# A change to a kernel

A Trainium2 kernel in Tile. Each change is traced through the code before it is run; then its result is given, and at the end why.

## The inputs

From the reference program:

~~~python
D_MODEL = 1024
BATCH = 1
SEQ = 1024
DEPTH = 1
DEC_BATCH = 8
DEC_SEQ = 1
PAST_LEN = 2048
PAGE_SIZE = 128
N_HEADS = 8
D_NOPE = 64
D_ROPE = 32
D_V = 64
Q_RANK = 384
KV_RANK = 256
ROPE_THETA = 10000.0
SM_SCALE = (D_NOPE + D_ROPE) ** -0.5
Q_BLOCK = 128
D_POOL = 512
POOL_WINDOWS = (2, 4, 8, 16)
N_POOL_GROUPS = len(POOL_WINDOWS)
POOL_GROUP = D_POOL // N_POOL_GROUPS
POOL_OUT_GROUP = D_MODEL // N_POOL_GROUPS
POOL_STATE = max(POOL_WINDOWS) - 1
D_FF = ((8 * D_MODEL // 3 + 255) // 256) * 256
IN_COLS = Q_RANK + KV_RANK + D_ROPE + D_POOL + 2 * D_MODEL
EPS = 1e-6
kernel_name = "mla_pool_parallel_gated_adaln_step"
_drawn_inputs = setup_inputs
def setup_inputs(seed: int = 0) -> dict:
    key = jax.random.key(seed)
    ks = iter(jax.random.split(key, 40))
    f32 = jnp.float32
    def nrm(shape, scale):
        return jax.random.normal(next(ks), shape, f32) * scale
    def gain(n):
        return 1.0 + 0.05 * jax.random.normal(next(ks), (DEPTH, n), f32)
    n_pages = PAST_LEN // PAGE_SIZE
    n_phys = (5 * DEC_BATCH * n_pages) // 4
    perm = jax.random.permutation(next(ks), n_phys)[: DEC_BATCH * n_pages]
    page_table = perm.reshape(DEC_BATCH, n_pages).astype(jnp.int32)
    return {
        "x_prompt": nrm((BATCH, SEQ, D_MODEL), 1.0),
        "x_sample": nrm((DEC_BATCH, DEC_SEQ, D_MODEL), 1.0),
        "cache_kv_latent": nrm((DEPTH, n_phys, PAGE_SIZE, KV_RANK), 1.0),
        "cache_k_rope": nrm((DEPTH, n_phys, PAGE_SIZE, D_ROPE), 1.0),
        "state_pool": nrm((DEPTH, DEC_BATCH, POOL_STATE, D_POOL), 1.0),
        "page_table": page_table,
        "c_prompt": nrm((BATCH, D_MODEL), 1.0),
        "c_sample": nrm((DEC_BATCH, D_MODEL), 1.0),
        "w_ada": nrm((DEPTH, D_MODEL, 6 * D_MODEL), D_MODEL ** -0.5),
        "b_ada": nrm((DEPTH, 6 * D_MODEL), 0.02),
        "g_norm1": gain(D_MODEL),
        "w_in": nrm((DEPTH, D_MODEL, IN_COLS), D_MODEL ** -0.5),
        "g_q_lat": gain(Q_RANK),
        "w_uq": nrm((DEPTH, Q_RANK, N_HEADS, D_NOPE + D_ROPE), Q_RANK ** -0.5),
        "g_kv_lat": gain(KV_RANK),
        "g_q_nope": gain(D_NOPE),
        "g_q_rope": gain(D_ROPE),
        "g_k_nope": gain(D_NOPE),
        "g_k_rope": gain(D_ROPE),
        "w_uk": nrm((DEPTH, KV_RANK, N_HEADS, D_NOPE), KV_RANK ** -0.5),
        "w_uv": nrm((DEPTH, KV_RANK, N_HEADS, D_V), KV_RANK ** -0.5),
        "w_attn_o": nrm((DEPTH, N_HEADS, D_V, D_MODEL), (N_HEADS * D_V) ** -0.5),
        "w_pool": nrm((DEPTH, N_POOL_GROUPS, POOL_GROUP, POOL_OUT_GROUP), POOL_GROUP ** -0.5),
        "s_pool": gain(D_MODEL),
        "w_out": nrm((DEPTH, D_MODEL, D_MODEL), D_MODEL ** -0.5),
        "g_norm2": gain(D_MODEL),
        "w_gu": nrm((DEPTH, D_MODEL, 2 * D_FF), D_MODEL ** -0.5),
        "w_down": nrm((DEPTH, D_FF, D_MODEL), D_FF ** -0.5),
    }
def setup_inputs(seed=0):
    import zlib
    import numpy as np
    out = dict(_drawn_inputs(seed))
    spreads = {}
    factors = {'cache_kv_latent': 4.802,
     'cache_k_rope': 8.0,
     'g_q_lat': 8.0,
     'g_q_nope': 8.0,
     'g_q_rope': 8.0,
     'g_k_nope': 8.0,
     's_pool': 3.064}
    for name, (base, spread) in spreads.items():
        noise = np.random.default_rng([zlib.crc32(name.encode()), seed]).standard_normal(out[name].shape)
        drawn = base * np.exp(spread * noise) if base else spread * noise
        out[name] = __import__('jax').numpy.asarray(drawn.astype(out[name].dtype))
    for name, factor in factors.items():
        out[name] = (out[name] * factor).astype(out[name].dtype)
    return out
~~~

## The kernel

This version passes the check below. Parts that the changes do not touch are left out, as marked.

~~~python
import numpy as np
from contextlib import ExitStack
import concourse.bacc as bacc
import concourse.bass as bass
import concourse.tile as tile
from concourse import mybir
from concourse.bass_utils import run_bass_kernel_spmd
F32 = mybir.dt.float32
F32R = mybir.dt.float32r
I32 = mybir.dt.int32
AF = mybir.ActivationFunctionType
ALU = mybir.AluOpType
AX = mybir.AxisListType
PSUM = bass.MemoryType.PSUM
DRAM = bass.MemoryType.DRAM
P = 128
DM = 1024
S = 1024
NB = 8
T = S + NB
C3 = T // 3
NCH = 3
H = 8
DN = 64
DR = 32
DH = DN + DR
QR = 384
KR = 256
NNAT = QR + KR + DR
DP = 512
FF = 2816
NF = FF // P
PAST = 2048
PG = 128
NPG = PAST // PG
NPHYS = 5 * NB * NPG // 4
EPS = 1e-6
# ... lines 38 to 44 stand in the diff
MB = max(BATCHES)
HB = 2
WNB = 3
# ... lines 48 to 61 stand in the diff
TKP, RPP, RPK = 1, 0, 0
PGB, LNB = 3, 4
PGN, RN = 2, 3
def _mm3(nc, out, sh, sl, mh, ml, first, last):
    nc.tensor.matmul(out, sh, mh, start=first, stop=False)
    nc.tensor.matmul(out, sh, ml, start=False, stop=False)
    nc.tensor.matmul(out, sl, mh, start=False, stop=last)
class _Urgent:
    def __init__(self, tc, mark):
        self.tc, self.mark = tc, mark
# ... lines 72 to 75 left out
class _K:
    def __init__(self, tc, I, O):
        self.tc, self.nc, self.I, self.O = tc, tc.nc, I, O
        self.ada_late = None
    def hi(self, eng, dst, src):
        nc = self.nc
        if eng == "a":
            nc.scalar.activation(dst, src, AF.Copy)
        elif eng == "p":
            nc.gpsimd.tensor_scalar(dst, src, 1.0, 0.0, ALU.mult, ALU.add)
        else:
            nc.vector.tensor_copy(dst, src)
    def split(self, dh, dl, src, eng="a", leng="v"):
        self.hi(eng, dh, src)
        e = self.nc.vector if leng == "v" else self.nc.gpsimd
        e.tensor_tensor(dl, src, dh.bitcast(F32), op=ALU.subtract)
    def weights(self, pool, src, kt, width, tag, eng="a", bufs=2, hbufs=None):
        nc = self.nc
        raw = pool.tile([P, kt, width], F32, name=tag + "_raw", tag=tag + "_raw", bufs=bufs)
        nc.sync.dma_start(raw, src)
        wh = pool.tile([P, kt, width], F32R, name=tag + "_hi", tag=tag + "_hi", bufs=hbufs or bufs)
        wl = pool.tile([P, kt, width], F32R, name=tag + "_lo", tag=tag + "_lo", bufs=hbufs or bufs)
        self.split(wh, wl, raw, eng)
        return wh, wl
    def dma(self, dst, src):
        with _Urgent(self.tc, self.mark):
            self.nc.sync.dma_start(dst, src)
    def gate_weights(self, src, head=None):
        w = self.wts[self.nraw % 2].tile([P, 8, P], F32, name="wraw")
        self.nraw += 1
        x = self.nc.sync.dma_start(w, src)
# ... lines 107 to 112 left out
    def ada_unit(self, i, pool, psp, ptag, g=None, dst=None):
        nc, I = self.nc, self.I
# ... lines 115 to 117 left out
        acc = psp.tile([P, 512], F32, name="ada_ps", tag=ptag)
        for kt in range(8):
# ... lines 120 to 123 left out
        self.ada_late = lambda: self.ada_sum(i, pool, acc, g, dst)
    def ada_pair(self, kt, pool, psp, hp):
        nc, I = self.nc, self.I
        acc = psp.tile([P, 512], F32, name="ada1", tag="tp")
        for n, i in enumerate((kt, 8 + kt)):
            if n:
                w = pool.tile([P, 8, P], F32, name="wada", bufs=WADA)
            else:
                w = hp.tile([P, T], F32, name=f"w{kt}", tag=f"hh{kt}")[:, :DM].rearrange("p (k m) -> p k m", k=8)
# ... lines 133 to 138 left out
        nc.scalar.activation(e, acc[:, 0:2 * P].rearrange("p (n c) -> p n c", n=2), AF.Copy)
        for n in range(2):
            nc.tensor.matmul(acc[:, 2 * P + 9 * n:2 * P + 9 * n + 9], e[:, n], self.esel, start=True, stop=True)
        acc = acc[:, 2 * P:2 * P + 18].rearrange("p (n c) -> p n c", n=2)
        nc.vector.tensor_tensor(self.mod[:, kt:kt + 9:8, :], acc,
                                self.bada[:, kt:kt + 9:8].unsqueeze(2).to_broadcast([P, 2, 9]), op=ALU.add)
        nc.vector.tensor_scalar(self.a1[:, kt], self.mod[:, 8 + kt], 1.0, self.gvec[:, 0, kt:kt + 1], ALU.add, ALU.mult)
# ... lines 146 to 150 left out
    def ada_sum(self, i, pool, acc, g, dst):
        nc = self.nc
        e = pool.tile([P, P], F32, name="ada_e", tag="ada_e", bufs=2)
        nc.scalar.activation(e, acc[:, 0:P], AF.Copy)
        nc.tensor.matmul(acc[:, P:P + 9], e, self.esel, start=True, stop=True)
        nc.vector.tensor_scalar(self.mod[:, i, :], acc[:, P:P + 9], self.bada[:, i:i + 1], None, ALU.add)
        if g is not None:
            nc.vector.tensor_scalar(dst, self.mod[:, i, :], 1.0, g, ALU.add, ALU.mult)
    def rope(self, eng, out, x, cc, ss, tmp, heads):
        cb = cc if heads is None else cc.unsqueeze(1).to_broadcast([P, heads, DR])
        if heads is None:
            s0, s1 = ss[:, 0:16], ss[:, 16:32]
        else:
            s0 = ss[:, 0:16].unsqueeze(1).to_broadcast([P, heads, 16])
            s1 = ss[:, 16:32].unsqueeze(1).to_broadcast([P, heads, 16])
        eng.tensor_tensor(tmp[..., 0:16], x[..., 16:32], s0, op=ALU.mult)
        eng.tensor_tensor(tmp[..., 16:32], x[..., 0:16], s1, op=ALU.mult)
        eng.tensor_tensor(out, x, cb, op=ALU.mult)
        eng.tensor_tensor(out, out, tmp, op=ALU.add)
    def build(self):
        tc, nc, I, O = self.tc, self.nc, self.I, self.O
        with ExitStack() as ctx:
            const = ctx.enter_context(tc.tile_pool(name="const", bufs=1))
            dram = ctx.enter_context(tc.tile_pool(name="dram", bufs=1, space=DRAM))
            self.dram = dram
# ... lines 176 to 182 left out
            self.eps = const.tile([P, 1], F32, name="eps")
            nc.vector.memset(self.eps, EPS)
            self.sT = const.tile([P, 8, 32], F32, name="sT")
            nc.vector.memset(self.sT, 0.0)
            nc.scalar.activation(self.sT[:, :, 0:9], cT, AF.Silu)
            self.mod = const.tile([P, 48, 9], F32, name="mod")
            self.a1 = const.tile([P, 8, 9], F32, name="a1")
            self.a2 = const.tile([P, 8, 9], F32, name="a2")
            self.ones = const.tile([P, P], F32, name="ones")
            nc.vector.memset(self.ones, 1.0)
            self.sga_d = dram.tile([8, P, T], F32, name="sga_d")
            self.gB_d = dram.tile([8, P, T], F32, name="gB_d")
# ... lines 195 to 199 left out
            self.o_d = dram.tile([4, P, T], F32, name="o_d")
            with ExitStack() as c:
                hp = c.enter_context(tc.tile_pool(name="hp", bufs=1, side="right"))
# ... lines 203 to 211 left out
    def front(self, hp, outer):
        tc, nc, I, O = self.tc, self.nc, self.I, self.O
        xs = [hp.tile([P, T], F32, name=f"x{kt}", tag=f"hl{kt}") for kt in range(8)]
        with ExitStack() as c:
            pst = c.enter_context(tc.tile_pool(name="ps1t", bufs=2, space=PSUM))
            self.ps = c.enter_context(tc.tile_pool(name="ps1", bufs=6, space=PSUM))
# ... lines 218 to 226 left out
            with tc.tile_pool(name="xp", bufs=1) as xp:
                tot = xp.tile([P, T], F32, name="rstd")
                for kt in range(8):
# ... lines 230 to 235 left out
                    else:
                        sq = xp.tile([P, T], F32, name="sq", bufs=2)
# ... lines 238 to 240 left out
                for kt in range(8):
                    self.ada_pair(kt, xp, pst, hp)
                    raw = xp.tile([P, NNAT], F32, name="wnraw", bufs=WNB)
# ... lines 244 to 246 left out
                sp = self.ps.tile([P, 16], F32, name="n1", tag="mm")
# ... lines 248 to 250 left out
                rs = xp.tile([P, 9], F32, name="rs1")
# ... lines 252 to 256 left out
                for i in range(NCH):
                    rb = self.ps.tile([P, 512], F32, name="rb", tag="mm")
                    c0, n = i * 512, min(512, T - i * 512)
# ... lines 260 to 270 left out
                for kt in range(8):
                    h, sh = xp.tile([P, S], F32, name="h", bufs=HB), self.mod[:, kt, 8:9]
                    nc.vector.scalar_tensor_tensor(h, xs[kt][:, NB:], self.a1[:, kt, 8:9], rstd[:, NB:], op0=ALU.mult,
                                                   op1=ALU.mult)
                    hh = hp.tile([P, T], F32R, name="hh", tag=f"hh{kt}")
                    hl = hp.tile([P, T], F32R, name="hl", tag=f"hl{kt}")
# ... lines 277 to 297 left out
                for k in range(3):
                    raw = xp.tile([P, 768], F32, name="wqraw", tag="wada", bufs=WADA)
                    nc.sync.dma_start(raw, I["w_uq"][k * P:(k + 1) * P])
                    self.split(wqh[:, k], wql[:, k], raw, "a", "p")
                for i, nm in enumerate(("w_uk", "w_uv")):
                    for k in range(2):
                        raw = xp.tile([P, 512], F32, name="wkraw", tag="wada", bufs=WADA)
                        nc.sync.dma_start(raw, I[nm][k * P:(k + 1) * P])
                        self.split(wkh[:, i, k], wkl[:, i, k], raw, "a", "p")
            self.wts = [outer.enter_context(tc.tile_pool(name="wtp0", bufs=1, side="right"))]
            self.natural(c, pst, gains, tabs, first, wqh, wql, wkh, wkl)
    def pair(self):
        return [self.ps.tile([P, 512], F32, name=n, tag="mm") for n in ("pa", "pb")]
    def latents(self, tt, pa, pb, kt):
        cols = slice(0, P) if tt == 8 else slice(NB + tt * P, NB + (tt + 1) * P)
        for w0, w1, acc in ((0, 384, pa[:, :384]), (384, 672, pb[:, :288])):
# ... lines 314 to 316 left out
        nc, I = self.nc, self.I
# ... lines 318 to 333 left out
    def natural(self, c, pst, gains, tabs, first, wqh, wql, wkh, wkl):
        tc, nc, I, O = self.tc, self.nc, self.I, self.O
        sm = c.enter_context(tc.tile_pool(name="qsm", bufs=4))
        npool = c.enter_context(tc.tile_pool(name="nat", bufs=2))
        wk = c.enter_context(tc.tile_pool(name="qwk", bufs=2))
        gql, gkv = gains[:, 0:384], gains[:, 384:640]
        gqk, (ccq, ssq_t, cck, ssk_t) = tabs
        def norms(tt, pa, pb):
# ... lines 342 to 347 left out
            rs = sm.tile([P, 3], F32, name="rs")
# ... lines 349 to 367 left out
        def heads(tt, ql, ck, kr):
# ... lines 369 to 383 left out
            sq = wk.tile([P, H, DH], F32, name="sqq", tag="junk", bufs=1)
# ... lines 385 to 439 left out
        for _ in range(n):
# ... lines 441 to 444 left out
        self.wts.append(c.enter_context(tc.tile_pool(name="wtp1", bufs=1, side="right")))
        wt = c.enter_context(tc.tile_pool(name="wtp", bufs=2, side="right"))
        self.nraw = self.nproj = 0
        gp = c.enter_context(tc.tile_pool(name="gp", bufs=1, side="right"))
        ev = c.enter_context(tc.tile_pool(name="ev", bufs=1, side="right"))
        ps = c.enter_context(tc.tile_pool(name="psg", bufs=2, space=PSUM))
        return gp, wt, ev, ps
    def proj(self, wpool, ps, src, tag="wt", head=None):
# ... lines 453 to 460 left out
            acc = ps.tile([P, 512], F32, name="pj", tag="pj")[:, :C3]
# ... lines 462 to 465 left out
        tc, nc, I, O = self.tc, self.nc, self.I, self.O
# ... lines 467 to 513 left out
            st = ev.tile([P, NB], F32, name="st")
# ... lines 515 to 526 left out
                    pb = ps.tile([P, 512], F32, name="pj", tag="pj")[:, :C3]
# ... lines 528 to 552 left out
    def attention(self):
        tc, nc, I, O = self.tc, self.nc, self.I, self.O
        with ExitStack() as c:
            wk = c.enter_context(tc.tile_pool(name="awk", bufs=2))
            sm = c.enter_context(tc.tile_pool(name="asm", bufs=4))
            c.enter_context(tc.tile_pool(name="gap", bufs=1)).tile([P, GAP], F32, name="gap") if GAP else None
# ... lines 559 to 565 left out
            def prep(h):
# ... lines 567 to 569 left out
                for n, c0 in enumerate((0, DH)):
                    for q4 in range(2):
# ... lines 572 to 574 left out
                        cs = slice(q4 * 512, q4 * 512 + 512)
# ... lines 576 to 579 left out
            def scores(h, G):
                qh, ql, kh, kl, v = heads[h]
                pn = wk.tile([P, 2, S], F32, name="pn")
                for i in range(2):
# ... lines 584 to 597 left out
                    two = len(scs) == 2
# ... lines 599 to 607 left out
            def values(h, G, pn):
# ... lines 609 to 636 left out
                last = None
                for kp in range(G + 1):
# ... lines 639 to 641 left out
                    last = cur
                mult(G, *last)
                ot = wk.tile([DN, 256], F32, name="ot")
# ... lines 645 to 661 left out
    def decode(self):
        tc, nc, I = self.tc, self.nc, self.I
        with ExitStack() as c:
            self.ap = c.enter_context(tc.tile_pool(name="dp", bufs=1))
            self.pg = c.enter_context(tc.tile_pool(name="dpg", bufs=2))
            self.sm = c.enter_context(tc.tile_pool(name="dsm", bufs=2))
            self.ak = c.enter_context(tc.tile_pool(name="dk", bufs=1))
            self.wk = c.enter_context(tc.tile_pool(name="dwk", bufs=2))
            self.psk = c.enter_context(tc.tile_pool(name="psk", bufs=3, space=PSUM))
            self.ps = c.enter_context(tc.tile_pool(name="psd", bufs=2, space=PSUM))
# ... lines 672 to 679 left out
            for n, g in enumerate(groups):
# ... lines 681 to 688 left out
                if n in lasts:
# ... lines 690 to 693 left out
                    left = [x for x in lasts if x > n]
# ... lines 695 to 698 left out
    def decode_setup(self):
        nc, I = self.nc, self.I
        ap, wk, sm, ps = self.ap, self.wk, self.sm, self.ps
# ... lines 702 to 711 left out
        raws = []
        for k in range(2):
            raw = self.wk.tile([P, 512], F32, name="wuraw", tag="dsq")
# ... lines 715 to 775 left out
    def load_pages(self, dst, src, regs):
        for i, r in enumerate(regs):
            self.page_dmas.append(self.nc.sync.dma_start(dst[:, i], src[bass.ds(r, 1)].rearrange("o p c -> p (o c)")))
    def page_group(self, b, t4):
        nc, I = self.nc, self.I
        wk, sm, ps, ap = self.wk, self.sm, self.ps, self.ap
        if t4 == 0:
            c0 = 520 if b % 2 else 256
            for w, q in ((self.wuh, self.qah), (self.wul, self.qal)):
                nc.scalar.activation(w[:, :, c0:c0 + H], q[:, b].bitcast(F32), AF.Copy)
# ... lines 786 to 792 left out
        self.group_dmas.append(None)
# ... lines 794 to 796 left out
        self.hi(KCE, kc, pg[:, :, KR:288])
        lat = []
        for i in range(0, 4, 2):
            lh = wk.tile([P, 2, KR], F32R, name="lh", bufs=4)
            ll = wk.tile([P, 2, KR], F32R, name="ll", bufs=4)
            self.split(lh, ll, pg[:, i:i + 2, 0:KR], "a", LATL[i // 2])
            lat.append((lh, ll))
        return (b, t4, kc, lat, self.nr, self.ssq)
    def group_scores(self, b, t4, kc, lat, nr, ssq):
        nc, wk, ps = self.nc, self.wk, self.ps
        j = b - self.first_of[b]
        def turn():
# ... lines 809 to 811 left out
            nc.scalar.activation(krT, tk[:, :P], AF.Copy)
            self.turned.append((krT, b, nr, j, t4))
        c0, ck, cq = (264, 0, 256) if b % 2 else (256, H, 0)
        for i in range(4):
# ... lines 816 to 821 left out
            sq = wk.tile([P, 2, 4, DN], F32, name="dsq")
            for half, (m0, n, o) in enumerate(((0, 256, 0), (c0, 264, ck))):
                kn = self.psk.tile([P, 512], F32, name="kn", tag="kn")
                for k in range(2):
                    s = slice(k * P, (k + 1) * P)
                    _mm3(nc, kn[:, :n], lh[:, i % 2, s], ll[:, i % 2, s], self.wuh[:, k, m0:m0 + n],
                         self.wul[:, k, m0:m0 + n], k == 0, k == 1)
                nc.scalar.activation(sq[:, half].rearrange("p h d -> p (h d)"), kn[:, o:o + 256], AF.Square)
            nc.scalar.activation(nr[:, 0, j, t], kn[:, cq:cq + H], AF.Copy)
            nc.vector.tensor_reduce(ssq[:, j, t], sq.rearrange("p a h d -> p (a h) d"), axis=AX.X, op=ALU.add)
# ... lines 832 to 838 left out
    def decode_batch(self, f, m, nr, ssq):
        nc, I = self.nc, self.I
        wk, sm, ps, ap = self.wk, self.sm, self.ps, self.ap
        self.ropes(0)
        ssq, nr = ssq[:, :m], nr[:, :, :m]
        nc.scalar.activation(ssq, ssq, AF.Sqrt, scale=1.0 / DN, bias=self.eps)
        nc.vector.reciprocal(ssq, ssq)
        S = ap.tile([P, MB, NPG + 1, H], F32, name="S")[:, :m]
# ... lines 847 to 850 left out
        nc.vector.tensor_tensor(body, body, nr[:, 1], op=ALU.add)
# ... lines 852 to 863 left out
        nc.vector.tensor_tensor(S, S, mb[:, :C].rearrange("p (a b) -> p a b", b=H).unsqueeze(2).to_broadcast(
            [P, m, NPG + 1, H]), op=ALU.subtract)
        p = S
        nc.scalar.activation(p, S, AF.Exp, scale=SM)
        acc = self.psa.tile([P, 512], F32, name="dacc", tag="da")
        W = KR + 1
        regs = []
        def rnd(t):
            ln = self.pg.tile([P, MB, W], F32, name="ln", bufs=LNB)
# ... lines 873 to 877 left out
            for j in range(m):
                nc.tensor.matmul(acc[32 * j:32 * j + 8, :W], p[:, j, t], ln[:, j], start=(t == 0), stop=False,
                                 tile_position=(0, 32 * j))
        def last():
            for j in range(m):
                ls = sm.tile([1, W], F32, name="lats", bufs=1)
                nc.vector.memset(ls[:, KR:W], 1.0)
                nc.sync.dma_start(ls[:, 0:KR], self.lat_s_d[f + j:f + j + 1])
                nc.tensor.matmul(acc[32 * j:32 * j + 8, :W], p[0:1, j, NPG], ls, start=False,
# ... lines 887 to 889 left out
            for j in range(m):
                rr = sm.tile([NB, 1], F32, name="drr")
                nc.vector.reciprocal(rr, acc[32 * j:32 * j + 8, KR:W])
# ... lines 893 to 897 left out
        return [(lambda t=t: rnd(t)) for t in range(NPG)] + [last]
    def decode_out(self):
        nc, I, ps, wk = self.nc, self.I, self.ps, self.wk
        wuv = self.pg.tile([P, 2, 512], F32, name="wuv", tag="pg", bufs=PGB)
        nc.sync.dma_start(wuv, I["w_uv"].rearrange("(k p) c -> p k c", p=P))
        o = ps.tile([P, 4, NB], F32, name="dout", tag="d")
        for h in range(H):
            r0 = (h % 2) * DN
            for k in range(2):
                nc.tensor.matmul(o[r0:r0 + DN, h // 2], wuv[:, k, h * DN:(h + 1) * DN], self.oL[:, k, :, h],
                                 start=(k == 0), stop=(k == 1), tile_position=(0, r0))
# ... lines 909 to 981 stand in the diff
            onesr = xw.tile([P, P], F32R, name="onesr", bufs=1)
# ... lines 983 to 1086 stand in the diff
    pos = np.concatenate([np.arange(S), np.full(P, PAST)]).astype(f)
    ang = (pos[:, None] * inv[None, :]).astype(f)
    tab = np.concatenate([np.cos(ang), np.sin(ang)], 1).astype(f)
    ropet = np.ascontiguousarray(tab.reshape(9, P, DR).transpose(1, 0, 2))
    esel = np.zeros((4, 32, 9), f)
    esel[:, np.arange(9), np.arange(9)] = 1
    icnt = np.zeros((4, 16), f)
    for g, w in enumerate(WINDOWS):
        icnt[g] = f(1.0) / np.minimum(np.arange(16) + 1, w).astype(f)
    icnt = np.ascontiguousarray(np.broadcast_to(icnt, (P, 4, 16)))
# ... lines 1097 to 1102 left out
def _layout(inp):
# ... lines 1104 to 1106 left out
    vec = lambda v: v.reshape(-1, P).T
# ... lines 1108 to 1111 left out
    d = {
        "xT": x.T.reshape(8, P, T),
        "cT": cc.T.reshape(8, P, 9).transpose(1, 0, 2),
# ... lines 1115 to 1126 left out
        "wo_t": _coltiles(a["w_attn_o"][0].reshape(H * DN, DM)),
        "wout_t": _coltiles(a["w_out"][0]),
        "wgu_t": _coltiles(a["w_gu"][0]),
        "wdn_t": _coltiles(a["w_down"][0]),
        "ptab": np.stack([a["page_table"].reshape(-1), np.concatenate(
            [a["page_table"][sum(BATCHES[:i]):sum(BATCHES[:i]) + n].T.reshape(-1) for i, n in enumerate(BATCHES)])])[None],
# ... lines 1133 to 1137 left out
_OUT = {
    "yT": [8, P, T],
# ... lines 1140 to 1146 left out
def _program(arrays):
    nc = bacc.Bacc("TRN2", target_bir_lowering=False, num_devices=1)
    I = {k: nc.dram_tensor(k, v.shape, mybir.dt.from_np(v.dtype), kind="ExternalInput").ap() for k, v in arrays.items()}
    O = {k: nc.dram_tensor("o_" + k, s, F32, kind="ExternalOutput").ap() for k, s in _OUT.items()}
    with tile.TileContext(nc, schedule_with_timeline_sim=True) as tc:
        _K(tc, I, O).build()
    return nc
def kernel(**inputs):
    arrays = _layout(inputs)
    nc = _program(arrays)
    res = run_bass_kernel_spmd(nc, [arrays], core_ids=[0]).results[0]
    o = {k: np.asarray(res["o_" + k]) for k in _OUT}
    y = o["yT"].reshape(DM, T).T
    return (np.ascontiguousarray(y[NB:])[None],
# ... lines 1161 to 1163 left out
            np.ascontiguousarray(o["ps_p"].reshape(DP, 15).T)[None, None],
# ... lines 1165 to 1167 left out
~~~

## The check

Each version is built for the chip and then run in the instruction-level simulator with its race detector on. The run must end, and the outputs must be finite and agree with the reference within bounds. A version can fail by a data race, a semaphore race, a deadlock, NaN or inf, wrong values, a read of memory that it has not written, or a refusal by the build. The simulator fills memory that was never written with NaN and refuses most reads of bytes that still belong to an earlier tile. Tile gives a tile its slot at its first write; tiles of one tag take their slots in the order in which the code first writes them, while other ready work may be reordered; a deadlock over slots is found when the kernel is built. The race detector takes semaphore waits and drains, with what follows from them, as order. Queue order serves between TensorE's matmuls and transposes, except in the row-tile case below; on another engine it does not order a compute instruction's write after an earlier compute instruction's read, whatever the distance. It also counts as data races, when nothing orders them, two engines on one PSUM bank and 32-partition quadrant, reads included; two matmuls from different row tiles of one tiling mode into one bank and quadrant; and two Pool instructions in which different Q7 cores both read or both write the same 16 partitions, the cores being counted from each operand's start partition. A wait on an engine's compute instruction covers its earlier compute instructions. Most reads of SBUF or PSUM bytes last written under another tensor's name are refused, padding included.

## Change 1, to the kernel above

~~~diff
--- before.py
+++ after.py
@@ -38,7 +38,9 @@
 SM = float(DH) ** -0.5
 WINDOWS = (2, 4, 8, 16)
 NEG = -1.0e30
-FPARTS = (6, 6, 5, 5)
+PARTS = (4, 4, 3)
+T2 = T // 2
+HC = T // 4
 PUMP = (0,)
 APUMP = (1,)
 BATCHES = (3, 3, 2)
@@ -48,14 +50,12 @@
 WADA = 5
 LATL = "vv"
 GWL = 'p'
-MTB = 4
 ADA = (0, 1, 1, 0)
 ORD = 2
 VL = "p"
 HOLD = (None,) * 20
 GAP = 0
-WOE = 'vppvppvp'
-FIN = ()
+WOE = 'pvppvppv'
 PLW = (4, 8)
 DLE = 'v'
 KCE = 'p'
@@ -909,73 +909,75 @@
         os = self.sm.tile([P, 4, NB], F32, name="dos")
         nc.vector.tensor_copy(os, o)
         nc.sync.dma_start(self.o_d[:, :, 0:NB].rearrange("a p c -> p a c"), os)
-    def gated_add(self, dst, acc, gt, j, res, i, pool):
-        nc = self.nc
-        s0 = NB if i == 0 else 0
-        nc.vector.scalar_tensor_tensor(dst[:, s0:], acc[:, s0:], gt[:, j, 8:9], res[:, s0:], op0=ALU.mult, op1=ALU.add)
-        if s0:
-            t = pool.tile([P, NB], F32, name="gas")
-            nc.vector.tensor_tensor(t, acc[:, :NB], gt[:, j, 0:8], op=ALU.mult)
-            nc.vector.tensor_tensor(dst[:, :NB], t, res[:, :NB], op=ALU.add)
     def back(self, c):
         tc, nc, I, O = self.tc, self.nc, self.I, self.O
-        pm = c.enter_context(tc.tile_pool(name="pm", bufs=2, space=PSUM))
-        ps = c.enter_context(tc.tile_pool(name="psb", bufs=6, space=PSUM))
-        mp = c.enter_context(tc.tile_pool(name="mp", bufs=1, side="right"))
-        xo = c.enter_context(tc.tile_pool(name="xo", bufs=1, side="right"))
+        M = c.enter_context(tc.tile_pool(name="M", bufs=1, side="right"))
         W = c.enter_context(tc.tile_pool(name="W", bufs=1))
-        fw = c.enter_context(tc.tile_pool(name="fw", bufs=2))
-        slot = lambda i, name: W.tile([P, T], F32R, name=name, tag=f"s{i}")
-        h2 = []
+        fw = c.enter_context(tc.tile_pool(name="fw", bufs=3))
+        sp = c.enter_context(tc.tile_pool(name="sp", bufs=1))
+        self.M, self.W, self.fw, self.sp = M, W, fw, sp
+        self.x1_d = self.dram.tile([8, P, T], F32, name="x1_d")
+        self.act_d = self.dram.tile([NF, P, T], F32, name="act_d")
+        m = lambda tag, name, dt=F32: M.tile([P, T2], dt, name=name, tag=tag)
+        self.m = m
+        seg = lambda ap, i: ap.rearrange("p (h n) -> p h n", h=2)[:, :, i * HC:(i + 1) * HC]
+        self.seg = seg
+        two = lambda t: t.rearrange("p (h n) -> p h n", h=2)
         with ExitStack() as r:
-            ev = r.enter_context(tc.tile_pool(name="evm", bufs=2, side="right"))
-            os = [xo.tile([P, 8, C3], F32R, name=f"o_{i}", tag=f"x{i}") for i in range(NCH)]
-            wlh = ev.tile([P, 8, P], F32R, name="wlh", bufs=1)
-            wll = ev.tile([P, 8, P], F32R, name="wll", bufs=1)
-            early = [mp.tile([P, C3], F32, name="ot", tag=t) for t in [f"{a}2_{j}" for j in (7, 6, 5, 4, 3) for a in ("ah", "al")][:9]]
-            tiles = lambda name, t: [[mp.tile([P, C3], F32, name=name, tag=f"{t}{i}_{j}") for j in range(8)]
-                                     for i in range(NCH)]
-            sa, part = tiles("sa2", "ah"), tiles("part", "al")
-            mh, ml = [[], [], []], [[], [], []]
+            pm = r.enter_context(tc.tile_pool(name="pm", bufs=2, space=PSUM))
+            ps = r.enter_context(tc.tile_pool(name="psb", bufs=3, space=PSUM))
+            xo = r.enter_context(tc.tile_pool(name="xo", bufs=1))
+            xw = r.enter_context(tc.tile_pool(name="xw", bufs=2))
+            os = [[None] * 4, [None] * 4]
+            six = [[m(f"c{i}_{8 + j}", "six") for j in range(8)] for i in range(2)]
+            wl = [[m(f"c1_{24 + 2 * n + q}", "wl", F32R) for q in range(2)] for n in range(2)]
+            sa, gb = [{}, {}], [{}, {}]
+            mh, ml = [[], []], [[], []]
             def heads(k, i):
-                ot = ev.tile([P, C3], F32, name="ot3") if k == 3 else early[k * NCH + i]
-                nc.sync.dma_start(ot, self.o_d[k][:, i * C3:(i + 1) * C3])
-                self.split(os[i][:, k], os[i][:, 4 + k], ot, "a")
-            def gated(i, j, acc):
-                t = ev.tile([P, C3], F32, name="mt", bufs=MTB)
-                nc.vector.scalar_tensor_tensor(t, sa[i][j], 1.0, acc, op0=ALU.add, op1=ALU.mult)
-                return t
+                ot = m(f"c1_{22 + i}" if k == 3 else f"c1_{16 + 2 * k + i}", "ot")
+                nc.sync.dma_start(two(ot), seg(self.o_d[k], i))
+                os[i][k] = [m(f"c0_{24 + 2 * i + n}" if k == 3 else f"c{i}_{2 * k + n}", "os", F32R) for n in range(2)]
+                self.split(*os[i][k], ot, "a")
+            def gates_in(i, j):
+                sa[i][j] = xo.tile([P, T2], F32, name="sa2", tag=f"x{j}") if i else m(f"c1_{16 + j}", "sa2")
+                gb[i][j] = m(f"c0_{16 + j}", "gb2")
+                nc.sync.dma_start(two(sa[i][j]), seg(self.sga_d[j], i))
+                nc.sync.dma_start(two(gb[i][j]), seg(self.gB_d[j], i))
             def rest(i, j):
                 if j == 0:
                     heads(3, i)
-                acc = pm.tile([P, 512], F32, name="pm", tag="pm")[:, :C3]
-                _mm3(nc, acc, wlh[:, j], wll[:, j], os[i][:, 3], os[i][:, 7], True, True)
-                t = gated(i, j, acc)
-                (nc.vector if i == 0 and j in FIN else nc.gpsimd).tensor_tensor(t, part[i][j], t, op=ALU.add)
-                mh[i].append(mp.tile([P, C3], F32R, name="mh", tag=f"ah{i}_{j}"))
-                ml[i].append(mp.tile([P, C3], F32R, name="ml", tag=f"al{i}_{j}"))
+                t = sp.tile([P, T2], F32, name="mt", tag=f"s{j % 4}")
+                for h in range(2):
+                    cs = slice(h * HC, (h + 1) * HC)
+                    acc = pm.tile([P, 512], F32, name="pm", tag="pm")[:, :HC]
+                    w = [z[j // 4].rearrange("p (j n) -> p j n", n=T2 // 4)[:, j % 4, :P] for z in wl]
+                    _mm3(nc, acc, *w, os[i][3][0][:, cs], os[i][3][1][:, cs], True, True)
+                    nc.vector.tensor_tensor(t[:, cs], acc, six[i][j][:, cs], op=ALU.add)
+                nc.vector.scalar_tensor_tensor(t, sa[i][j], 1.0, t, op0=ALU.add, op1=ALU.mult)
+                nc.gpsimd.tensor_tensor(t, gb[i][j], t, op=ALU.add)
+                mh[i].append(m(f"c{i}_{j}", "mh", F32R))
+                ml[i].append(m(f"c{i}_{8 + j}", "ml", F32R))
                 self.split(mh[i][j], ml[i][j], t, "a")
-            with tc.tile_pool(name="wtm", bufs=2, side="right") as wt:
-                for k in range(3):
-                    for i in range(NCH):
-                        heads(k, i)
-                for j in range(8):
-                    raw = wt.tile([P, 4, P], F32, name="wo_raw")
-                    nc.sync.dma_start(raw, I["wo_t"][j])
-                    wh = wt.tile([P, 3, P], F32R, name="wo_hi")
-                    wl = wt.tile([P, 3, P], F32R, name="wo_lo")
-                    self.split(wh, wl, raw[:, 0:3], "a")
-                    self.split(wlh[:, j], wll[:, j], raw[:, 3], "a")
-                    for i in range(NCH):
-                        cs = slice(i * C3, (i + 1) * C3)
-                        nc.sync.dma_start(sa[i][j], self.sga_d[j][:, cs])
-                        nc.sync.dma_start(part[i][j], self.gB_d[j][:, cs])
-                        acc = pm.tile([P, 512], F32, name="pm", tag="pm")[:, :C3]
+            for k in range(3):
+                for i in range(2):
+                    heads(k, i)
+            for j in range(8):
+                raw = m(f"c0_{16 + j % 3}", "wo_raw")[:, :512].rearrange("p (k m) -> p k m", k=4)
+                nc.sync.dma_start(raw, I["wo_t"][j])
+                wh, wlo = (m(f"c0_{19 + 2 * (j % 2) + n}", "wo", F32R)[:, :384].rearrange("p (k m) -> p k m", k=3)
+                           for n in range(2))
+                self.split(wh, wlo, raw[:, 0:3], "a")
+                w = [z[j // 4].rearrange("p (j n) -> p j n", n=T2 // 4)[:, j % 4, :P] for z in wl]
+                self.split(*w, raw[:, 3], "a")
+                for i in range(2):
+                    for h in range(2):
+                        cs = slice(h * HC, (h + 1) * HC)
+                        acc = pm.tile([P, 512], F32, name="pm", tag="pm")[:, :HC]
                         for k in range(3):
-                            _mm3(nc, acc, wh[:, k], wl[:, k], os[i][:, k], os[i][:, 4 + k], k == 0, k == 2)
-                        t = gated(i, j, acc)
-                        nc.gpsimd.tensor_tensor(part[i][j], part[i][j], t, op=ALU.add)
-            xw = r.enter_context(tc.tile_pool(name="xw", bufs=2))
+                            _mm3(nc, acc, wh[:, k], wlo[:, k], os[i][k][0][:, cs], os[i][k][1][:, cs], k == 0, k == 2)
+                        nc.scalar.activation(six[i][j][:, cs], acc, AF.Copy)
+            for j in range(8):
+                gates_in(0, j)
             gt1, gt2 = self.mod[:, 16:24, :], self.mod[:, 40:48, :]
             sh2 = self.mod[:, 24:32, :]
             nc.vector.tensor_scalar(gt1, gt1, 0.5, None, ALU.mult)
@@ -983,104 +985,238 @@
             nc.scalar.activation(onesr, self.ones, AF.Copy)
             for j in range(8):
                 rest(0, j)
-            wo, x1 = [], []
-            for i in range(NCH):
-                cs = slice(i * C3, (i + 1) * C3)
-                st = ps.tile([P, 512], F32, name="st2", tag="mm")[:, :C3]
-                x1.append(xo.tile([P, 8, C3], F32, name=f"x1_{i}", tag=f"x{i}"))
+            self.comb = []
+            for i in range(2):
+                st = ps.tile([P, 2, 512], F32, name="st2", tag="mm")[:, :, :HC]
+                x1 = [xo.tile([P, T2], F32, name="x1b", tag=f"x{j}") if i else m(f"c1_{16 + j}", "x1a")
+                      for j in range(8)]
                 sqs = []
                 def stat(j):
-                    nc.tensor.matmul(st, onesr, sqs[j][0], start=(j == 0), stop=False)
-                    nc.tensor.matmul(st, onesr, sqs[j][1], start=False, stop=(j == 7))
+                    for h in range(2):
+                        for n in range(2):
+                            nc.tensor.matmul(st[:, h], onesr, sqs[j][n][:, h * HC:(h + 1) * HC],
+                                             start=(j == 0 and n == 0), stop=(j == 7 and n == 1))
                 for j in range(8):
+                    raw = fw.tile([P, 8, P], F32, name="fraw")
+                    nc.sync.dma_start(raw, I["wout_t"][j])
+                    wh, wlo = (W.tile([P, 8, P], F32R, name="wout", tag=f"w{3 + 2 * (j % 2) + n}") for n in range(2))
+                    self.split(wh, wlo, raw, "a", WOE[j])
                     if i == 0:
-                        raw = fw.tile([P, 8, P], F32, name="fraw")
-                        nc.sync.dma_start(raw, I["wout_t"][j])
-                        a, b = (slot(2 * j + n, f"wout{n}")[:, :DM].rearrange("p (k m) -> p k m", k=8) for n in range(2))
-                        self.split(a, b, raw, "a", WOE[j])
-                        wo.append((a, b))
-                    xr = xw.tile([P, C3], F32, name="xr")
-                    nc.sync.dma_start(xr, I["xT"][j][:, cs])
-                    acc = ps.tile([P, 512], F32, name="pj", tag="mm")[:, :C3]
-                    for k in range(8):
-                        _mm3(nc, acc, wo[j][0][:, k], wo[j][1][:, k], mh[i][k], ml[i][k], k == 0, k == 7)
-                    if i + 1 < NCH:
-                        rest(i + 1, j)
-                    self.gated_add(x1[i][:, j], acc, gt1, j, xr, i, xw)
-                    sq = xw.tile([P, C3], F32, name="sq2")
-                    nc.gpsimd.tensor_tensor(sq, x1[i][:, j], x1[i][:, j], op=ALU.mult)
-                    sqh = xw.tile([P, C3], F32R, name="sqh")
-                    sql = xw.tile([P, C3], F32R, name="sql")
+                        gates_in(1, j)
+                    xr = xw.tile([P, T2], F32, name="xr")
+                    nc.sync.dma_start(two(xr), seg(I["xT"][j], i))
+                    acc = ps.tile([P, 2, 512], F32, name="pj", tag="mm")[:, :, :HC]
+                    for h in range(2):
+                        cs = slice(h * HC, (h + 1) * HC)
+                        for k in range(8):
+                            _mm3(nc, acc[:, h], wh[:, k], wlo[:, k], mh[i][k][:, cs], ml[i][k][:, cs], k == 0, k == 7)
+                    if i == 0:
+                        rest(1, j)
+                    x = x1[j]
+                    nc.vector.scalar_tensor_tensor(two(x), acc, gt1[:, j, 8:9], two(xr), op0=ALU.mult, op1=ALU.add)
+                    if i == 0:
+                        t = xw.tile([P, NB], F32, name="gas")
+                        nc.vector.tensor_tensor(t, acc[:, 0, :NB], gt1[:, j, 0:8], op=ALU.mult)
+                        nc.vector.tensor_tensor(x[:, :NB], t, xr[:, :NB], op=ALU.add)
+                    nc.sync.dma_start(seg(self.x1_d[j], i), two(x))
+                    sq = xw.tile([P, T2], F32, name="sq2", bufs=1)
+                    nc.scalar.activation(sq, x, AF.Square)
+                    sqh = xw.tile([P, T2], F32R, name="sqh")
+                    sql = xw.tile([P, T2], F32R, name="sql")
                     self.split(sqh, sql, sq, "a")
                     sqs.append((sqh, sql))
                     if j:
                         stat(j - 1)
                 stat(7)
-                rs = xw.tile([P, C3], F32, name="rstd2", bufs=1)
-                nc.scalar.activation(rs, st, AF.Sqrt, scale=1.0 / DM, bias=self.eps)
+                rs = xw.tile([P, T2], F32, name="rstd2", bufs=1)
+                nc.scalar.activation(two(rs), st, AF.Sqrt, scale=1.0 / DM, bias=self.eps)
                 nc.vector.reciprocal(rs, rs)
-                hh, hl = [], []
-                s0 = NB if i == 0 else 0
                 for j in range(8):
-                    t = xw.tile([P, C3], F32, name="t2")
-                    nc.vector.tensor_tensor(t, x1[i][:, j], rs, op=ALU.mult)
-                    nc.gpsimd.tensor_scalar(t[:, s0:], t[:, s0:], self.a2[:, j, 8:9], sh2[:, j, 8:9], ALU.mult, ALU.add)
-                    if s0:
-                        nc.vector.tensor_tensor(t[:, :NB], t[:, :NB], self.a2[:, j, 0:8], op=ALU.mult)
-                        nc.vector.tensor_tensor(t[:, :NB], t[:, :NB], sh2[:, j, 0:8], op=ALU.add)
-                    hh.append(mp.tile([P, C3], F32R, name="h2h", tag=f"ah{i}_{j}"))
-                    hl.append(mp.tile([P, C3], F32R, name="h2l", tag=f"al{i}_{j}"))
-                    self.split(hh[j], hl[j], t, "a")
-                h2.append((hh, hl))
-        self.feed_forward(c, ps, slot, fw, x1, h2, gt2)
-    def feed_forward(self, c, ps, slot, fw, x1, h2, gt2):
+                    x = x1[j]
+                    nc.vector.tensor_tensor(x, x, rs, op=ALU.mult)
+                    if i == 0:
+                        ts = xw.tile([P, NB], F32, name="gas")
+                        nc.vector.tensor_tensor(ts, x[:, :NB], self.a2[:, j, 0:8], op=ALU.mult)
+                    nc.scalar.activation(x, x, AF.Identity, scale=self.a2[:, j, 8:9], bias=sh2[:, j, 8:9])
+                    if i == 0:
+                        nc.vector.tensor_tensor(x[:, :NB], ts, sh2[:, j, 0:8], op=ALU.add)
+                cm = self.combos(i, 4)
+                for r2 in range(2):
+                    self.combine(cm, r2, [(x1[4 * r2 + 2 * q], x1[4 * r2 + 2 * q + 1]) for q in range(2)])
+                self.comb.append(cm)
+        self.feed_forward(c, gt2)
+    def combos(self, i, n):
+        return [[[self.m(f"c{i}_{14 * r + 2 * o + hl}", "cmb", F32R).rearrange("p (q n) -> p q n", q=2)
+                  for r in range((n + 1) // 2)] for hl in range(2)] for o in range(7)]
+    def combine(self, cm, r, pairs):
+        nc = self.nc
+        n = len(pairs)
+        b = [[z[:, 0:HC] for z in p] + [z[:, HC:T2] for z in p] for p in pairs]
+        T1, T2_, T3, T4 = (self.sp.tile([P, T2], F32, name="tcm", tag=f"s{k}").rearrange("p (q n) -> p q n", q=2)
+                           for k in range(4))
+        for q, (b11, b21, b12, b22) in enumerate(b):
+            nc.vector.tensor_tensor(T1[:, q], b12, b11, op=ALU.subtract)
+            nc.gpsimd.tensor_tensor(T3[:, q], b22, b12, op=ALU.subtract)
+            nc.vector.tensor_tensor(T2_[:, q], b22, T1[:, q], op=ALU.subtract)
+            nc.gpsimd.tensor_tensor(T4[:, q], b21, T2_[:, q], op=ALU.subtract)
+        for o, src in enumerate((0, 1, T2_, T3, T1, 3, T4)):
+            hi, lo = (cm[o][hl][r] for hl in range(2))
+            if isinstance(src, int):
+                for q in range(n):
+                    self.split(hi[:, q], lo[:, q], b[q][src], "a")
+            else:
+                self.split(hi[:, :n], lo[:, :n], src[:, :n], "a")
+    def left(self, a11, a12, a21, a22, n):
+        nc = self.nc
+        s1, s2, s3, s4 = (self.sp.tile([P, T2], F32, name="scm", tag=f"s{k}")[:, :n * P].rearrange(
+            "p (k m) -> p k m", k=n) for k in range(4))
+        nc.gpsimd.tensor_tensor(s1, a21, a22, op=ALU.add)
+        nc.gpsimd.tensor_tensor(s2, s1, a11, op=ALU.subtract)
+        nc.gpsimd.tensor_tensor(s3, a11, a21, op=ALU.subtract)
+        nc.gpsimd.tensor_tensor(s4, a12, s2, op=ALU.subtract)
+        out = []
+        for o, src in enumerate((a11, a12, s2, s3, s1, s4, a22)):
+            w = self.W.tile([P, 8, P], F32R, name="wst", tag=f"w{o}")
+            self.split(w[:, 0:n], w[:, 4:4 + n], src, "a")
+            out.append((w[:, 0:n], w[:, 4:4 + n]))
+        return out
+    def product(self, acc, o, w, cm, n, more=False):
+        nc = self.nc
+        kw = dict(skip_group_check=True) if more else {}
+        for q in range(n):
+            (sh, sl), mh, ml = w[o], cm[o][0][q // 2][:, q % 2], cm[o][1][q // 2][:, q % 2]
+            nc.tensor.matmul(acc, sh[:, q], mh, start=(q == 0 and not more), stop=False, **kw)
+            nc.tensor.matmul(acc, sh[:, q], ml, start=False, stop=False, **kw)
+            nc.tensor.matmul(acc, sl[:, q], mh, start=False, stop=(q == n - 1), **kw)
+    def feed_forward(self, c, gt2):
         tc, nc, I, O = self.tc, self.nc, self.I, self.O
-        fa = c.enter_context(tc.tile_pool(name="fa", bufs=1))
-        ev = c.enter_context(tc.tile_pool(name="ffe", bufs=2))
-        self.nw = 0
-        def wload(src, kt):
-            raw = fw.tile([P, 8, P], F32, name="fraw")
-            nc.sync.dma_start(raw[:, :kt], src)
-            i = 2 * (self.nw % 4)
-            self.nw += 1
-            a, b = (slot(i + n, f"fw{n}")[:, :kt * P].rearrange("p (k m) -> p k m", k=kt) for n in range(2))
-            self.split(a, b, raw[:, :kt], "a")
-            return a, b
+        ps = c.enter_context(tc.tile_pool(name="psf", bufs=8, space=PSUM))
+        bank = lambda name: ps.tile([P, 512], F32, name=name, tag="f")[:, :HC]
+        with tc.tile_pool(name="ffe", bufs=2) as ev:
+            t = lambda name: ev.tile([P, HC], F32, name=name)
+            for f in range(NF):
+                raws = []
+                for n in range(2):
+                    raw = self.fw.tile([P, 8, P], F32, name="fraw")
+                    nc.sync.dma_start(raw, I["wgu_t"][n * NF + f])
+                    raws.append(raw)
+                w = self.left(raws[0][:, 0::2], raws[0][:, 1::2], raws[1][:, 0::2], raws[1][:, 1::2], 4)
+                run = lambda acc, o, i, more=False: self.product(acc, o, w, self.comb[i], 4, more)
+                b, p1, u2, u4, c11, sg, act, d, u22 = ([None, None] for _ in range(9))
+                for i in range(2):
+                    b[i] = bank("fb")
+                    run(b[i], 0, i)
+                    p1[i] = t("p1")
+                    nc.scalar.activation(p1[i], b[i], AF.Copy)
+                for i in range(2):
+                    a = bank("fa")
+                    run(a, 1, i)
+                    c11[i] = t("c11")
+                    nc.vector.tensor_tensor(c11[i], a, p1[i], op=ALU.add)
+                for i in range(2):
+                    run(b[i], 2, i, True)
+                    u2[i] = t("u2")
+                    nc.scalar.activation(u2[i], b[i], AF.Copy)
+                for i in range(2):
+                    d[i] = bank("fd")
+                    run(d[i], 3, i)
+                    nc.scalar.activation(c11[i], c11[i], AF.Silu)
+                for i in range(2):
+                    run(b[i], 4, i, True)
+                    u4[i] = t("u4")
+                    nc.scalar.activation(u4[i], b[i], AF.Copy)
+                    u22[i] = t("u22")
+                    nc.vector.tensor_tensor(u22[i], d[i], u4[i], op=ALU.add)
+                for i in range(2):
+                    run(b[i], 5, i, True)
+                    sg[i] = t("sg")
+                    nc.scalar.activation(sg[i], b[i], AF.Silu)
+                    act[i] = ev.tile([P, T2], F32, name="act")
+                    nc.gpsimd.tensor_tensor(act[i][:, HC:], sg[i], u22[i], op=ALU.mult)
+                for i in range(2):
+                    run(d[i], 6, i, True)
+                    nc.vector.tensor_tensor(u2[i], d[i], u2[i], op=ALU.add)
+                    nc.gpsimd.tensor_tensor(act[i][:, :HC], c11[i], u2[i], op=ALU.mult)
+                    nc.sync.dma_start(self.seg(self.act_d[f], i), act[i].rearrange("p (h n) -> p h n", h=2))
+        xp = c.enter_context(tc.tile_pool(name="xp2", bufs=1))
+        xs = []
+        for j in (0, 4, 1, 5, 2, 6, 3, 7):
+            x = xp.tile([P, T], F32, name="xacc", tag=f"xa{j}")
+            nc.sync.dma_start(x, self.x1_d[j])
+            xs.append((j, x))
+        xs = [x for _, x in sorted(xs, key=lambda z: z[0])]
+        smp = xp.tile([P, 8, NB], F32, name="smp")
+        nc.vector.memset(smp, 0.0)
+        def add(mt, i, h, acc):
+            c0 = h * T2 + i * HC
+            s0 = NB if c0 == 0 else 0
+            x = xs[mt][:, c0 + s0:c0 + HC]
+            nc.vector.scalar_tensor_tensor(x, acc[:, s0:], gt2[:, mt, 8:9], x, op0=ALU.mult, op1=ALU.add)
+            if s0:
+                nc.vector.tensor_tensor(smp[:, mt], acc[:, :NB], smp[:, mt], op=ALU.add)
+        def out(mt, i, h):
+            c0 = h * T2 + i * HC
+            if c0 == 0:
+                x = xs[mt][:, :NB]
+                nc.vector.tensor_tensor(smp[:, mt], smp[:, mt], gt2[:, mt, 0:8], op=ALU.mult)
+                nc.vector.tensor_tensor(x, x, smp[:, mt], op=ALU.add)
+            nc.sync.dma_start(O["yT"][mt][:, c0:c0 + HC], xs[mt][:, c0:c0 + HC])
         f0 = 0
-        for pi, n in enumerate(FPARTS):
-            act = []
-            for q in range(n):
-                f = f0 + q
-                ws = [wload(I["wgu_t"][f], 8), wload(I["wgu_t"][NF + f], 8)]
-                if q < 4:
-                    a, b = slot(8 + 2 * q, "acth"), slot(9 + 2 * q, "actl")
-                else:
-                    a = fa.tile([P, T], F32R, name=f"acth{q}")
-                    b = fa.tile([P, T], F32R, name=f"actl{q}")
-                act.append((a, b))
-                for i in range(NCH):
-                    cs = slice(i * C3, (i + 1) * C3)
-                    accs = []
-                    for wh, wl in ws:
-                        acc = ps.tile([P, 512], F32, name="pj", tag="mm")[:, :C3]
-                        for k in range(8):
-                            _mm3(nc, acc, wh[:, k], wl[:, k], h2[i][0][k], h2[i][1][k], k == 0, k == 7)
-                        accs.append(acc)
-                    s = ev.tile([P, C3], F32, name="silu")
-                    nc.scalar.activation(s, accs[0], AF.Silu)
-                    nc.vector.tensor_tensor(s, s, accs[1], op=ALU.mult)
-                    self.split(a[:, cs], b[:, cs], s, "a")
-            for j in range(8):
-                wh, wl = wload(I["wdn_t"][j][:, f0:f0 + n], n)
-                for i in range(NCH):
-                    cs = slice(i * C3, (i + 1) * C3)
-                    acc = ps.tile([P, 512], F32, name="pj", tag="mm")[:, :C3]
-                    for q in range(n):
-                        _mm3(nc, acc, wh[:, q], wl[:, q], act[q][0][:, cs], act[q][1][:, cs], q == 0, q == n - 1)
-                    self.gated_add(x1[i][:, j], acc, gt2, j, x1[i][:, j], i, ev)
-                    if pi == len(FPARTS) - 1:
-                        nc.sync.dma_start(O["yT"][j][:, cs], x1[i][:, j])
-            f0 += n
+        for part, n in enumerate(PARTS):
+            cms = [self.combos(i, n) for i in range(2)]
+            for r in range((n + 1) // 2):
+                for i in range(2):
+                    pairs = []
+                    for q in range(2 * r, min(n, 2 * r + 2)):
+                        z = xp.tile([P, 2, T2], F32, name="actr")
+                        for k in range(2):
+                            nc.sync.dma_start(z[:, k].rearrange("p (h n) -> p h n", h=2),
+                                              self.seg(self.act_d[f0 + 2 * q + k], i))
+                        pairs.append((z[:, 0], z[:, 1]))
+                    self.combine(cms[i], r, pairs)
+            for j in range(4):
+                raws = []
+                for k in range(2):
+                    raw = self.fw.tile([P, 8, P], F32, name="fraw")[:, :2 * n]
+                    nc.sync.dma_start(raw, I["wdn_t"][j + 4 * k][:, f0:f0 + 2 * n])
+                    raws.append(raw)
+                w = self.left(raws[0][:, 0::2], raws[0][:, 1::2], raws[1][:, 0::2], raws[1][:, 1::2], n)
+                run = lambda acc, o, i, more=False: self.product(acc, o, w, cms[i], n, more)
+                last = part == len(PARTS) - 1
+                b, d = [None, None], [None, None]
+                for i in range(2):
+                    b[i] = bank("fb")
+                    run(b[i], 0, i)
+                    add(j, i, 0, b[i])
+                for i in range(2):
+                    a = bank("fa")
+                    run(a, 1, i)
+                    add(j, i, 0, a)
+                    if last:
+                        out(j, i, 0)
+                for i in range(2):
+                    run(b[i], 2, i, True)
+                    add(j + 4, i, 0, b[i])
+                for i in range(2):
+                    d[i] = bank("fd")
+                    run(d[i], 3, i)
+                    add(j + 4, i, 1, d[i])
+                for i in range(2):
+                    run(b[i], 4, i, True)
+                    add(j + 4, i, 1, b[i])
+                    if last:
+                        out(j + 4, i, 1)
+                for i in range(2):
+                    run(b[i], 5, i, True)
+                    add(j, i, 1, b[i])
+                    if last:
+                        out(j, i, 1)
+                for i in range(2):
+                    run(d[i], 6, i, True)
+                    add(j + 4, i, 0, d[i])
+                    if last:
+                        out(j + 4, i, 0)
+            f0 += 2 * n
 def _tables():
     f = np.float32
     inv = (f(1.0) / (f(10000.0) ** (np.arange(0, DR, 2, dtype=f) / f(DR)))).astype(f)
~~~

### Trace

1. The diff, hunk by hunk.
 - Constants: `FPARTS`, `MTB` and `FIN` go; `PARTS = (4, 4, 3)`, `T2 = 516` and `HC = 258` come; `WOE` is permuted.
 - `back`: right-side pool `M` (bufs=1, tags `c0_0`..`c1_27`, 2064 B a partition each). Also `W` (`w0`..`w6`), `fw` with 3 buffers, `sp` (`s0`..`s3`), `xo` and `xw`, DRAM `x1_d` and `act_d`, PSUM `pm` 2 and `psb` 3.
 - `back`: `heads`, `gates_in` and `rest` are rewritten on halves of columns. `gates_in(0, j)` is a new loop after the `wo` loop.
 - `back`, second loop: `x1`, statistics, modulation, then `combine`.
 - New `combos`, `combine`, `left`, `product`: a seven-product block scheme.
 - `feed_forward`: 8 PSUM buffers, one bank each, reopened groups, activations through `act_d`, output from `xs`.

2. Constants. 2·(4+4+3) = 22 = `NF`, so `f0` runs 0, 8, 16 and the last slice is `16:22`. `T2 * 2` is 1032 = `T`, and `seg` picks columns i·258.. and 516+i·258... Samples 0..7 fall only in i = 0, h = 0. Coverage is complete.

3. PSUM in `back`. `ps` tiles are `[P, 2, 512]` F32, two banks; 3·2 + 2 = 8 banks. Each `acc[:, h]` starts a bank and is 258 columns wide. Can `st` starve `pj`? First writes run pj0, pj1, st (`stat(0)` comes at j = 1), pj2. The third takes slot 2, and pj2 takes pj0's slot once its reads end. No cycle here.

4. The algebra. `left` yields a11, a12, s2 = a21+a22−a11, s3 = a11−a21, s1, s4 = a12−s2, a22. `combine` yields b11, b21, T2 = b22−b12+b11, T3 = b22−b12, T1, b22, T4 = b21−T2. Bank `fb` holds P1, then P1+s2·T2, then +s1·T1, then +s4·b22 = c12. `fd` holds s3·T3, then +a22·T4. So c21 = u2 + fd, c22 = fd + u4, c11 = P1 + P2. Gate is c11 and c12, up is c21 and c22, and `act` multiplies matching halves. The identities hold. In the down step `add` sends the same sums to j and j+4, h by h, and each block gets both its terms before `out`.

5. Reopened groups. `product(..., more=True)` writes with start=False into a bank whose bits its own first product set. The PSUM page of the Trainium skill says a matmul without `first_mm` accumulates where the bit is set, and that a synchronised mid-group read is allowed. One tile owns each bank, so no other start clears it.

6. Now the shared tags of `M`, one buffer each. The printed lines give:
 - `os`, k < 3: `c{i}_0`..`c{i}_5`; `os`, k = 3: `c0_24`..`c0_27`.
 - `ot`, k < 3: `c1_16`..`c1_21`; `ot`, k = 3: `c1_22` for i = 0, `c1_23` for i = 1.
 - `six`: `c{i}_8`..`c{i}_15`; `wl`: `c1_24`..`c1_27`.
 - `wo_raw`: `c0_16`..`c0_18`; `wo`: `c0_19`..`c0_22`.
 - `sa`, i = 0: `c1_{16 + j}`, that is `c1_16`..`c1_23`; `gb`: `c0_16`..`c0_23`.
 - `mh`: `c{i}_0`..`c{i}_7`; `ml`: `c{i}_8`..`c{i}_15`; `x1a`: `c1_16`..`c1_23`.

7. `mh[0][0]` onto `os[0][0]`: the reader of `os`, k < 3, is the `wo` loop, which does not depend on `mh`. Closed by loop order. `ml[i][j]` onto `six[i][j]`: `rest` reads `six[i][j]` when forming `t`, then writes `ml` from `t`. The read precedes the write in the dependency chain, so the slot frees.

8. Question: who holds `c1_22` when `heads(3, 0)` wants it? The code order after the `wo` loop is
`for j in range(8): gates_in(0, j)`, then the `gt1` lines and `onesr`, then `for j in range(8): rest(0, j)`.
 - `gates_in(0, 6)`: i = 0, so `sa[0][6] = m("c1_22", "sa2")`, and `nc.sync.dma_start(two(sa[i][j]), seg(self.sga_d[j], i))` is its first write. Nothing printed used `c1_22` before, so the slot goes to `sa[0][6]`.
 - `rest(0, 0)`: `if j == 0: heads(3, i)`, so `ot = m(f"c1_{22+i}" if k == 3 ...)` = `c1_22`. Its first write is the DMA from `self.o_d[3]`. This comes second on the tag, so it needs `sa[0][6]` released.

9. When is `sa[0][6]` released? Its only reader is in `rest(0, 6)`: `nc.vector.scalar_tensor_tensor(t, sa[i][j], 1.0, t, ...)`. There `t` was written by `nc.vector.tensor_tensor(t[:, cs], acc, six[i][j][:, cs], ...)`, and `acc` comes from `_mm3(nc, acc, *w, os[i][3][0][:, cs], os[i][3][1][:, cs], True, True)`. `os[0][3]` is made by `self.split(*os[i][k], ot, "a")` from that same `ot`.
 So the `ot` load waits for the release of `sa[0][6]`; the release waits for its reader; the reader waits for `acc`, for `os[0][3]`, and for the `ot` load. The cycle is closed.

10. Can something open it? The pool is `tc.tile_pool(name="M", bufs=1, side="right")` and `m` passes no bufs, so the tag has one slot. First writes on one tag keep code order, so `ot` cannot go ahead of `sa[0][6]`. `rest(0, 6)` has no path around `os[0][3]`. For i = 1, `ot` on `c1_23` follows `sa[0][7]`, read in `rest(0, 7)`, which does not need that `ot`; and `x1a[7]` is written later, at j = 7. That one alone would be sound; only i = 0 is caught.

11. The remaining places, briefly. `gb[1][j]` onto `gb[0][j]`: read in `rest(0, j)`, which completes before `gates_in(1, j)` needs it. `x1a[j]` on `c1_{16+j}` follows `sa[0][j]`, which is read earlier. The two halves of `wl` hold four weight columns of 128 at a 129 pitch, with `[..., :P]` kept, all inside 516.

12. Space: `M` 56·2080 = 116480 (2064 B padded to a multiple of 32), `W` 28672, `fw` 12288, `sp` 8320, `xo` 16640, `xw` about 17 KB; near 200 KB before constants, against about 208 KiB (212992 B) usable. The constants are partly left out, so the total cannot be formed; nothing printed exceeds the limit.

13. Weighing. The arithmetic, banks and groups trace clean, and no race was found. The slot cycle on `c1_22` in steps 8 and 9 does not depend on the schedule, since both first writes are fixed in order and the dependency is one of data. It should be met when the kernel is built, before any simulated instruction, and is forecast as a deadlock. A refusal for space is the weaker alternative.

Verdict before the run: it deadlocks (chance of passing: 4 in 100).

### Result

The version deadlocked.

~~~text
DeadlockException: Deadlock detected!
Tile wout_12157 (needed by I-12159, InstActivation from kernel.py::83) is waiting for a slot of tag 'w3' of pool 'W' (bufs=1); all of that tag's slots are held by wout_11969.
Tile fraw_12434 (needed by I-12435, InstDMACopy from kernel.py::1001) is waiting for a slot of tag 'fraw' (without tag= or offset=, a tile's tag is its name) of pool 'fw' (bufs=3); all of that tag's slots are held by fraw_12155, fraw_12248, fraw_12341.
Tile wout_12250 (needed by I-12252, InstActivation from kernel.py::83) is waiting for a slot of tag 'w5' of pool 'W' (bufs=1); all of that tag's slots are held by wout_12064.
Tile ot_11816 (needed by I-11817, InstDMACopy from kernel.py::938) is waiting for a slot of tag 'c1_22' of pool 'M' (bufs=1); all of that tag's slots are held by sa2_11805.
Tile ot_12028 (needed by I-12029, InstDMACopy from kernel.py::938) is waiting for a slot of tag 'c1_23' of pool 'M' (bufs=1); all of that tag's slots are held by sa2_11809.
Tile xr_12165 (needed by I-12166, InstDMACopy from kernel.py::1007) is waiting for a slot of tag 'xr' (without tag= or offset=, a tile's tag is its name) of pool 'xw' (bufs=2); all of that tag's slots are held by xr_11977, xr_12072.
Tile gb2_12627 (needed by I-12629, InstDMACopy from kernel.py::945) is waiting for a slot of tag 'c0_23' of pool 'M' (bufs=1); all of that tag's slots are held by gb2_11810.
Tile gb2_12162 (needed by I-12164, InstDMACopy from kernel.py::945) is waiting for a slot of tag 'c0_18' of pool 'M' (bufs=1); all of that tag's slots are held by gb2_11790.
Tile gb2_11974 (needed by I-11976, InstDMACopy from kernel.py::945) is waiting for a slot of tag 'c0_16' of pool 'M' (bufs=1); all of that tag's slots are held by gb2_11782.
Tile gb2_12069 (needed by I-12071, InstDMACopy from kernel.py::945) is waiting for a slot of tag 'c0_17' of pool 'M' (bufs=1); all of that tag's slots are held by gb2_11786.
[cut]
~~~

## Trying a fix

Steps 8 and 9 found it: `ot_11816` (I-11817) waits for tag 'c1_22' of pool 'M' (bufs=1), held by `sa2_11805`, which is `sa[0][6]`. The other printed waits follow; the message is cut. The repair must write and split the k = 3 `ot` tiles before `gates_in(0, j)`.

~~~diff
--- before.py
+++ after.py
@@ -945,6 +945,4 @@
                 nc.sync.dma_start(two(gb[i][j]), seg(self.gB_d[j], i))
             def rest(i, j):
-                if j == 0:
-                    heads(3, i)
                 t = sp.tile([P, T2], F32, name="mt", tag=f"s{j % 4}")
                 for h in range(2):
@@ -977,4 +975,6 @@
                             _mm3(nc, acc, wh[:, k], wlo[:, k], os[i][k][0][:, cs], os[i][k][1][:, cs], k == 0, k == 2)
                         nc.scalar.activation(six[i][j][:, cs], acc, AF.Copy)
+            for i in range(2):
+                heads(3, i)
             for j in range(8):
                 gates_in(0, j)
~~~

Both `ot` tiles now come first on `c1_22` and `c1_23`, and their only readers are the splits into `c0_24`..`c0_27`, which nothing holds, so `sa[0][6]` and `sa[0][7]` follow freely. No tile or byte is added. The later tag chains, PSUM counts and algebra trace clean. What remains is a second fault behind the deadlock: the single `actr` buffer filled twice before `combine`, the space total with left-out constants, or rounding of the seven-product scheme. Chance of passing: 77 in 100.

The patched version passed the check.

The pass confirms that both k = 3 `ot` tiles fit ahead of `gates_in(0, j)`; it was not run on a chip. It cures the fault, but "must" is too strong. For i = 1, step 10 found the old order sound, and no run tested leaving it. For i = 0, another tag for `ot`, such as `c1_6`, which is next written only by `mh[1][6]`, is an untried alternative. With the patch the `sa[0][6]` and `sa[0][7]` loads wait for those splits.

## Why change 1 failed

Rule: on a tag with one slot, first writes keep code order, so no use of the earlier tile may depend on the later tile. Pool `M` has `bufs=1`, and the change puts `sa[0][6]` and then the k = 3 `ot` of i = 0 on its tag `c1_22`. Before the change the k = 3 load had a tag of its own, `ot3` in `evm` with `bufs=2`, so no gate tile could hold its slot.

On a chip. The build stops while the instructions are being ordered, so no program exists and nothing reaches a chip.

The trace in hindsight. The verdict before the run was right, and steps 8 to 10 decided it. Step 10 is right that the `c1_23` order is no cycle of its own; the message lists it as a blocked follower. Step 11 is false in "`gb[1][j]` onto `gb[0][j]`: read in `rest(0, j)`, which completes before `gates_in(1, j)` needs it": in the failing version `rest(0, j)` never completes, and the message shows those `gb2` tiles waiting. The claim holds once `heads(3, 0)` is moved. Step 7's "so the slot frees" for `six[i][j]` and step 11's claim that `sa[0][j]` is read before `x1a[j]` hold likewise only then, since those reads also wait for `os[0][3]`. Step 4 is inexact in "each block gets both its terms": `add(j, i, 1, b[i])` runs once for each j, i and part, so the c12 block gets a single sum. Step 1 calls `gates_in` rewritten, but it is new. Step 12 left the space sum open because constants are left out, and it added up `back` only: in `feed_forward` the pool `xp2` (37408 B) stands in place of `xo` and `xw`, which makes 203168 B before constants. The patched version, which changes no size, settles that the kernel fits. The same pass settles the algebra and reopened groups of steps 4 and 5 for the simulator. It also shows that the single `actr` buffer, which the forecast doubted, does not deadlock.

To carry over. When tiles share a one-buffer tag, list the first writes in code order and check that no use of the earlier tile depends on the later tile.
